# A change to a kernel

A Trainium2 kernel in raw Bass. Each change is traced through the code before it is run; then its result is given, and at the end why.

## The inputs

From the reference program:

~~~python
D_MODEL = 1024
BATCH = 1
SEQ = 512
DEPTH = 2
N_BRANCHES = 4
BRANCH_WIDTH = D_MODEL // 4
HEAD_DIM = 64
N_HEADS = BRANCH_WIDTH // HEAD_DIM
HGRN_CHUNK = 64
IDX_HEADS = 8
IDX_DIM = 32
TOPK_MAX = 256
Q_BLOCK = 128
ROPE_THETA = 10000.0
RWKV_W_LORA = 32
RWKV_A_LORA = 32
RWKV_V_LORA = 32
RWKV_G_LORA = 64
RWKV_COLS = 3 * BRANCH_WIDTH + RWKV_W_LORA + RWKV_A_LORA + RWKV_G_LORA
D_FF = 4 * D_MODEL
NORM_EPS = 1e-6
RWKV_GN_EPS = 64e-5
MASK_VALUE = -1e30
COL_SIZES = (
    BRANCH_WIDTH, BRANCH_WIDTH, BRANCH_WIDTH, BRANCH_WIDTH,
    BRANCH_WIDTH, BRANCH_WIDTH, BRANCH_WIDTH,
    IDX_HEADS * IDX_DIM, IDX_DIM, IDX_HEADS,
    RWKV_COLS,
    BRANCH_WIDTH, BRANCH_WIDTH, BRANCH_WIDTH, N_HEADS,
    N_BRANCHES * D_MODEL,
)
IN_COLS = sum(COL_SIZES)
kernel_name = 'hybrid_gated_hgrn2_dsa_rwkv7_fox'
F32 = jnp.float32
_drawn_inputs = setup_inputs
def setup_inputs(seed: int = 0) -> dict:
    key = jax.random.key(seed)
    ks = jax.random.split(key, 32)
    W = BRANCH_WIDTH
    def nrm(k, shape, scale):
        return scale * jax.random.normal(k, shape, F32)
    def gain(k, n):
        return 1.0 + nrm(k, (DEPTH, n), 0.02)
    return {
        'x': nrm(ks[0], (BATCH, SEQ, D_MODEL), 1.0),
        'norm_mix_pre': gain(ks[1], D_MODEL),
        'norm_mix_post': gain(ks[2], D_MODEL),
        'norm_mlp_pre': gain(ks[3], D_MODEL),
        'norm_mlp_post': gain(ks[4], D_MODEL),
        'w_in': nrm(ks[5], (DEPTH, D_MODEL, IN_COLS), D_MODEL ** -0.5),
        'w_branch': nrm(ks[6], (DEPTH, N_BRANCHES, W, D_MODEL), W ** -0.5),
        'w_out': nrm(ks[7], (DEPTH, D_MODEL, D_MODEL), D_MODEL ** -0.5),
        'hgrn_lb_logits': nrm(ks[8], (DEPTH, W), 1.0),
        'hgrn_norm_w': gain(ks[9], HEAD_DIM),
        'fox_f_bias': 2.0 + nrm(ks[10], (DEPTH, N_HEADS), 0.5),
        'rwkv_mu': jax.random.uniform(ks[11], (DEPTH, RWKV_COLS), F32),
        'rwkv_w0': -3.0 + nrm(ks[12], (DEPTH, W), 1.0),
        'rwkv_w2': nrm(ks[13], (DEPTH, RWKV_W_LORA, W), 0.5 * RWKV_W_LORA ** -0.5),
        'rwkv_a0': nrm(ks[14], (DEPTH, W), 0.5),
        'rwkv_a2': nrm(ks[15], (DEPTH, RWKV_A_LORA, W), RWKV_A_LORA ** -0.5),
        'rwkv_g2': nrm(ks[16], (DEPTH, RWKV_G_LORA, W), RWKV_G_LORA ** -0.5),
        'rwkv_k_k': 0.85 + nrm(ks[17], (DEPTH, W), 0.05),
        'rwkv_k_a': 1.0 + nrm(ks[18], (DEPTH, W), 0.05),
        'rwkv_r_k': nrm(ks[19], (DEPTH, N_HEADS, HEAD_DIM), 0.1),
        'rwkv_ln_w': gain(ks[20], W),
        'rwkv_ln_b': nrm(ks[21], (DEPTH, W), 0.02),
        'rwkv_v0': nrm(ks[22], (DEPTH - 1, W), 0.5),
        'rwkv_v1': nrm(ks[23], (DEPTH - 1, W, RWKV_V_LORA), W ** -0.5),
        'rwkv_v2': nrm(ks[24], (DEPTH - 1, RWKV_V_LORA, W), RWKV_V_LORA ** -0.5),
        'w_up': nrm(ks[25], (DEPTH, D_MODEL, D_FF), D_MODEL ** -0.5),
        'w_down': nrm(ks[26], (DEPTH, D_FF, D_MODEL), D_FF ** -0.5),
    }
def setup_inputs(seed=0):
    import zlib
    import numpy as np
    out = dict(_drawn_inputs(seed))
    spreads = {}
    factors = {'norm_mlp_pre': 2.72,
     'norm_mlp_post': 2.907,
     'hgrn_norm_w': 13.517,
     'rwkv_ln_w': 19.107,
     'rwkv_ln_b': 18.539,
     'norm_mix_post': 2.749,
     'fox_f_bias': 5.521,
     'rwkv_r_k': 4.058}
    for name, (base, spread) in spreads.items():
        noise = np.random.default_rng([zlib.crc32(name.encode()), seed]).standard_normal(out[name].shape)
        drawn = base * np.exp(spread * noise) if base else spread * noise
        out[name] = jnp.asarray(drawn.astype(out[name].dtype))
    for name, factor in factors.items():
        out[name] = (out[name] * factor).astype(out[name].dtype)
    return out
~~~

## The kernel

This version passes the check below. Parts that the changes do not touch are left out, as marked.

~~~python
import numpy as np
import concourse.bass as bass
from concourse import mybir
from contextlib import ExitStack
LAYERS, T, D = 2, 512, 1024
P = 128
KT = D // P
W = D // 4
HD = 64
H = W // HD
NT = T // P
FT = W // P
IH, IDIM, TOPK = 8, 32, min(256, T // 4)
# ... lines 14 to 19 left out
SLOTS, AHEAD = 4, 3
# ... lines 21 to 30 left out
UNIT = {name: (kind, "dve" if name in RAW[:3] else "act") for name, kind, _ in PROJ_A + PROJ_B + PROJ_C + PROJ_D}
UNIT.update({f"gate{n}": ("fm", "act") for n in range(4)}, out=("fm", "act"))
UNIT.update({f"branch{n}": ("br", "dve") for n in range(4)})
ORDER = [(name, 0, n) for name, _, n in PROJ_A + PROJ_B + PROJ_C]
ORDER += [("gate0", 0, 4), ("branch0", 0, 4), ("gate0", 4, 8), ("branch0", 4, 8), ("gate1", 0, 4)]
ORDER += [("branch1", 0, 4), ("gate1", 4, 8), ("branch1", 4, 8), ("dq", 0, 2), ("dk", 0, 2), ("gate2", 0, 3)]
ORDER += [("dv", 0, 2), ("gate2", 3, 4), ("branch2", 0, 4), ("gate2", 4, 8), ("branch2", 4, 8), ("gate3", 0, 4)]
ORDER += [("branch3", 0, 4), ("gate3", 4, 8), ("branch3", 4, 8), ("out", 0, KT)]
DENSE = [(name, i) + UNIT[name] for name, i0, i1 in ORDER for i in range(i0, i1)]
MLP0 = len(DENSE)
BANK0 = -MLP0 % 4
INDEX = {(n, i): k for k, (n, i, _, _) in enumerate(DENSE)}
# ... lines 43 to 45 left out
CHUNK_OF, FIRST_OF = [], []
for k, (name, i, kind, _) in enumerate(DENSE):
    if kind == "br" and i % 4:
        CHUNK_OF.append(CHUNK_OF[-1])
    else:
        CHUNK_OF.append(len(FIRST_OF))
# ... lines 52 to 56 left out
FREED_BY = [max(k for k in range(MLP0) if CHUNK_OF[k] == c) + (DENSE[FIRST_OF[c]][2:] == ("tm", "act") and DENSE[FIRST_OF[c]][1] == 0)
            for c in range(MLP_CHUNK0)] + list(range(MLP0, UNITS))
SKIPPED = (INDEX[("bq", 0)], INDEX[("bk", 0)])
assert (CHUNKS + len(SKIPPED)) % SLOTS == 0 and (MLP_CHUNK0 + len(SKIPPED)) % SLOTS == 0
SLOT = [(c + sum(CHUNK_OF[k] <= c for k in SKIPPED)) % SLOTS for c in range(CHUNKS + AHEAD + 1)]
LOADS = [SLOT[:CHUNKS].count(i) for i in range(SLOTS)]
LOADED = [SLOT[:c + 1].count(SLOT[c]) for c in range(CHUNKS)] + [LOADS[i] + 1 for i in range(AHEAD + 1)]
assert all(SLOT[CHUNK_OF[INDEX[(n, 0)]]] < SLOTS - 1 for n in ("ai", "bv", "dv"))
BEFORE = [max((b for b in range(c) if SLOT[b] == SLOT[c]), default=None) for c in range(CHUNKS)]
END, _n = [], 0
for _, _, kind, _ in DENSE:
    _n += FT if kind == "br" else KT
    END.append(_n)
def schedule():
    reach, taken, gated = {}, {}, {}
    at = 0
    def place(key, steps, limit):
        nonlocal at
        at = max(at, min(at + steps, END[INDEX[limit]]))
        reach[key], taken[key], gated[key] = at, at - TAKE_LAG, at - GATE_LAG
    def all_of(key, last):
        nonlocal at
        end = END[INDEX[last]]
        at = max(at, end)
        reach[key], taken[key], gated[key] = at, max(end, at - TAKE_LAG), max(end, at - GATE_LAG)
    all_of("A0", ("aq", 1))
    all_of("A", ("ag", 1))
    for lv in range(8):
        place(("a_level", lv), FILL["a_level"][lv], ("cl", 0))
    for c in range(NT + 1):
        place(("a_keys", c), FILL["a_keys"], ("cl", 0))
    for c in range(NT):
        place(("a_chunk", c), FILL["a_chunk"], ("cl", 0))
    for i in range(2):
        place(("a_norm", i), FILL["a_norm"], ("cl", 0))
    all_of("B", ("bv", 1))
    for r in range(7):
        place(("b_rope", r), FILL["b_rope"][r], ("branch0", KT - 1))
# ... lines 95 to 101 stand in the diff
        for n in range(2):
            place(("b_att", i, n), FILL["b_att"][n][i % 2], ("gate1", 3))
            taken[("b_att", i, n)] = held
    all_of("C", ("gate1", 3))
    place("c_start", FILL["c_start"], ("gate2", 2))
    for i in range(2):
        place(("c_prep", i), FILL["c_prep"][i], ("gate2", 2))
    for c in range(NT):
        for n in range(2):
            place(("c_mask", c, n), FILL["c_mask"], ("gate2", 2))
        for lv in range(1, 7):
            for n in range(2):
                place(("c_level", c, lv, n), FILL["c_level"][n], ("gate2", 2))
        for i in range(3):
            place(("c_out", c, i), FILL["c_out"][i], ("gate2", 2))
    for i in range(2):
        place(("c_norm", i), FILL["c_norm"], ("dv", 1))
    all_of("D", ("gate2", 3))
    for i in range(2):
        place(("d_prep", i), FILL["d_prep"], ("gate3", 3))
    taken[("d_prep", 1)] = at
    held = at
    for i in range(16):
        for n in range(2):
            place(("d_att", i, n), FILL["d_att"][n], ("gate3", 3))
# ... lines 127 to 131 left out
FILL = {"a_level": (8, 8, 8, 8, 8, 8, 8, 8), "a_keys": 2, "a_chunk": 2, "a_norm": 4, "b_rope": (8, 4, 4, 3, 3, 3, 3), "b_ix": 1, "b_topk": (5, 6),
# ... lines 133 to 144 left out
for name, n in (("ones", P), ("eps", 1), ("ident", P), ("blk", P), ("roth", P), ("roti", P), ("rep", P), ("reprot", P),
# ... lines 146 to 151 left out
def constants():
# ... lines 153 to 155 left out
    put("ident", (i == j) * 1.0)
# ... lines 157 to 190 left out
    def at(self, layer, k):
        return self.handle, layer * self.per_layer + k
    def up(self, times=1):
        self.count += times
        return self.handle, 1
def trunk_kernel(nc, x_in, wproj, wmerge, wrest, par_in, con_in, mask_in, rope_in, out):
# ... lines 197 to 201 left out
    with ctx:
# ... lines 203 to 205 left out
        def signal(name, per_layer):
            signals.append(Signal(ctx.enter_context(nc.semaphore(name)), name, per_layer))
            return signals[-1]
# ... lines 209 to 242 left out
        def C(name, lo=0, hi=P, n=P):
            return con[lo:hi, CC[name]:CC[name] + n]
# ... lines 245 to 248 left out
        def heads(ap):
            return ap.rearrange("p (h t) -> p h t", h=H)
        def over_heads(ap):
            return ap[:, None, :].to_broadcast([P, H, P])
# ... lines 253 to 260 left out
        def level(side, k):
            m = (side * len(LEVELS) + k) * P
            return over_heads(msk[:, m:m + P])
        def half(i):
            return slab[:, i // 2, (i % 2) * T:(i % 2 + 1) * T]
        c_halves = [half(i) for i in (24, 25, 26, 27, 28, 29, 31, 18, 19)]
        c_pairs = [slab[:, 12, :], slab[:, 13, :]]
        lora = par[:, NPAR:NPAR + 256]
        v1w = par[:, NPAR + 256:NPAR + 320].rearrange("p (t n) -> p t n", t=FT)
        v2w = par[0:32, NPAR + 320:NPAR + 576]
        once = ctx.enter_context(nc.semaphore("tables_loaded"))
        ones_loaded = ctx.enter_context(nc.semaphore("ones_loaded"))
        par_first = ctx.enter_context(nc.semaphore("params_first_loaded"))
        masks_loaded = ctx.enter_context(nc.semaphore("masks_loaded"))
        x_loaded = [ctx.enter_context(nc.semaphore(f"x_loaded_{i}")) for i in range(4)]
        masks_ready = ctx.enter_context(nc.semaphore("masks_ready"))
        cleared = ctx.enter_context(nc.semaphore("buffers_cleared"))
        carrier = ctx.enter_context(nc.semaphore("wait_carrier"))
        stored = ctx.enter_context(nc.semaphore("out_stored"))
        rope_in_ = signal("rope_loaded", 16)
        w_arrived = [ctx.enter_context(nc.semaphore(f"weights_arrived_{s}")) for s in range(SLOTS)]
        par_loaded = signal("params_loaded", 32)
        x_tiles = signal("x_updated", 2 * KT)
        dense_done = signal("dense_done", UNITS)
        w_hi_done = signal("weights_hi_ready", CHUNKS)
        w_split = signal("weights_split", CHUNKS)
        act_took = signal("act_took_dense", ACT0)
        dve_took = signal("dve_took_dense", DVE0 + 16 * QUARTERS)
        relu_done = signal("relu_ready", 8 * QUARTERS)
        hid_hi = signal("hidden_hi_ready", 8 * QUARTERS)
        dve_step = signal("dve_step", 175)
        act_step = signal("act_step", 7)
        squared = signal("squared", 4 * KT)
        sumsq = signal("sum_of_squares", 4)
        added = signal("squares_added", 2 * (KT - 2))
        xsummed = signal("x_squares_added", KT - 1)
        v_ready = signal("eps_term_ready", 1)
        rstd_done = signal("rstd_by_exp", 3)
        rstd_tr = signal("rstd_transposed", 1)
        rstd_col = signal("rstd_column_ready", 1)
        h_hi = signal("h_hi_ready", 2 * KT)
        h_ready = signal("h_ready", 2 * KT)
        h_raw = signal("h_normalized_raw", KT)
        h_norm_hi = signal("h_normalized_hi", KT)
        h_norm = signal("h_normalized", KT)
        a_prep = signal("a_gate_logit_ready", 1)
        a_ln = signal("a_log_gate_ready", 1)
        a_sig = signal("a_sigmoids_ready", 4)
        a_diff = signal("a_decay_exponents_ready", 7)
        a_exp = signal("a_decays_ready", 7)
        a_ops = signal("a_level_operands_ready", 8)
        a_kd = signal("a_key_exponents_ready", 1)
        a_kde = signal("a_key_decays_ready", 1)
        a_kops = signal("a_chunk_operands_ready", 1)
        a_sc = signal("a_scores_ready", 8 * NT)
        a_sc_used = signal("a_scores_taken", 8 * NT)
        a_tr = signal("a_keys_transposed", 4)
# ... lines 318 to 370 left out
        c_m = signal("c_pairwise_ready", 6 * NT)
        c_mu = signal("c_pairwise_masked", 6 * NT)
        c_x1 = signal("c_inverse_started", NT)
# ... lines 374 to 379 left out
        c_u = signal("c_solution_ready", NT)
# ... lines 381 to 400 left out
        def _(sp):
# ... lines 402 to 418 left out
            with sp.Fori(0, LAYERS) as layer:
                def rows(src, per_layer, at, n=1):
                    return src[bass.ds(sp.snap(layer * per_layer + at), n)]
                for c in range(SLOTS, MLP_CHUNK0):
                    name, i, kind, _ = DENSE[FIRST_OF[c]]
                    sp.wait_ge(*dense_done.at(layer, FREED_BY[BEFORE[c]] + 1))
                    if kind == "br":
# ... lines 426 to 446 left out
        def _(pe):
# ... lines 448 to 450 left out
            with pe.Fori(0, LAYERS) as L:
# ... lines 452 to 460 left out
                def begin(d):
                    name, i, kind, _ = DENSE[d]
                    c = CHUNK_OF[d]
                    if kind == "br":
# ... lines 465 to 467 left out
                    if kind == "tm" or d == 0:
                        c += i == 0
                    if d == FIRST_OF[CHUNK_OF[d]]:
# ... lines 471 to 474 left out
                def dense(place_):
                    for s_ in range(step[0], REACH[place_]):
                        d = sum(e <= s_ for e in END)
                        name, i, kind, _ = DENSE[d]
                        k = s_ - (END[d - 1] if d else 0)
                        c = CHUNK_OF[d]
                        src = u if name in RAW or name == "out" else hn
                        if k == 0:
                            begin(d)
                        if name == "bs":
                            pe.wait_ge(*h_norm.at(L, k + 1))
                        o_ = bank(d)
                        if kind == "tm":
                            tt = 2 * i + k // 4
                            pair = SLOT[c - i]
                            for k_ in (2 * (k % 4), 2 * (k % 4) + 1):
                                ins = product3(o_[:, (tt % 2) * W:(tt % 2 + 1) * W].rearrange("p (a n) -> p a n", a=2),
                                               [h[:, k_, tt * P:(tt + 1) * P] for h in src],
                                               [w[:, pair:pair + 2, k_ * P:(k_ + 1) * P] for w in wsp], k_ == 0, k_ == KT - 1)
                        elif kind == "br":
                            ins = product3(o_[:, :], weights(c, i % 4 * FT + k), [v[:, int(name[-1]) % 2, k, :] for v in y],
                                           k == 0, k == FT - 1)
                        else:
                            ins = product3(o_[:, :], weights(c, k), [v[:, k, :] for v in src], k == 0, k == KT - 1)
                        if s_ + 1 == END[d]:
                            ins.then_inc(*dense_done.up())
                    step[0] = REACH[place_]
                def enter():
                    begin(0)
                    begin(1)
                    for k in range(KT):
# ... lines 506 to 511 left out
                        ins = mm(ps[4][:, :], C("ones"), xsq[:, k, :], start=k == 0, stop=k == KT - 1)
                    ins.then_inc(*sumsq.up())
                    step[0] = END[1]
                def norm_total(j, b, first):
                    pe.wait_ge(*added.at(L, (j + 1) // 2 * (KT - 2)))
                    mm(ps[b][:, :], C("ones"), rstd[:, :], start=first, stop=False)
                    pe.wait_ge(*squared.at(L, (j + 1) * KT))
                    mm(ps[b][:, :], C("ones"), tmp[:, (KT - 1) % 4, :], start=False, stop=True).then_inc(*sumsq.up())
                def attention(which, q, k, v, pt):
                    base = 16 * which
                    def logits(p):
# ... lines 523 to 533 left out
                        if not last:
                            for side in range(2):
                                mm(ps[4 + side][:, b * P:n], C("ident"), C("cneg"), start=False, stop=True).then_inc(*at_lg.up())
                    def transposed(i):
# ... lines 538 to 540 left out
                        for j in range(i // H + 1):
                            ins = pe.transpose(ps[6][:, j * P:(j + 1) * P], S(6 + i % 4 // 2, i % 2)[:, j * P:(j + 1) * P],
                                               C("ident"))
# ... lines 544 to 558 left out
                    for p in range(8):
                        if p + 1 < 8:
                            logits(p + 1)
                        dense(("bd"[which] + "_att", 2 * p, 0))
                        transposed(2 * p)
                        dense(("bd"[which] + "_att", 2 * p, 1))
                        if p:
                            outputs(p - 1)
                        dense(("bd"[which] + "_att", 2 * p + 1, 0))
                        transposed(2 * p + 1)
                        dense(("bd"[which] + "_att", 2 * p + 1, 1))
# ... lines 570 to 582 left out
                dense("A0")
                pe.wait_ge(once, ONCE)
                pe.wait_ge(*rstd_done.at(L, 1))
                for tt in range(NT):
                    ins = pe.transpose(ps[7][:, tt * P:(tt + 1) * P], rstd[:, tt * P:(tt + 1) * P], C("ident"))
                ins.then_inc(*rstd_tr.up())
                dense("A")
                pe.wait_ge(*rstd_col.at(L, 1))
                E, k_ = S(5), S(1)
                for lv in range(8):
                    dense(("a_level", lv))
# ... lines 594 to 611 left out
                dense(("a_keys", 0))
                pe.wait_ge(*a_kops.at(L, 1))
                for c in range(NT):
# ... lines 615 to 618 left out
                    for t in range(FT):
                        ins = pe.transpose(ps[4][:, t * P:(t + 1) * P], S(19)[:, t, c * P:(c + 1) * P], C("ident"))
                    ins.then_inc(*a_tr.up())
                    dense(("a_keys", c + 1))
# ... lines 623 to 625 left out
                pe.wait_ge(*act_took.at(L, TAKEN_BY["act"][INDEX[("ai", 1)]]))
                for c in range(NT):
# ... lines 628 to 645 left out
                    dense(("a_chunk", c))
                dense(("a_norm", 0))
                pe.wait_ge(*a_sq.at(L, 2))
                for t in range(FT):
                    mm(ps[4 + t][:, :], C("blk"), S(19, t), start=True, stop=True).then_inc(*a_ss.up())
                dense(("a_norm", 1))
                dense("B")
                pe.wait_ge(*a_var.at(L, 1))
                pe.wait_ge(*act_took.at(L, TAKEN_BY["act"][INDEX[("bs", 0)]]))
                for tt in range(NT):
                    ins = pe.transpose(ps[7][:, tt * P:(tt + 1) * P], small[:, tt * P:(tt + 1) * P], C("ident"))
                ins.then_inc(*b_iwt.up())
                for r, (src, t, con_name) in enumerate(((8, 0, "roth"), (8, 1, "roth"), (9, 0, "roth"), (9, 1, "roth"),
                                                        (11, 0, "roti"), (11, 1, "roti"))):
                    if r >= 2:
                        pe.wait_ge(*b_rope.at(L, r - 1))
                    mm(ps[4 + r % 2][:, :], C(con_name), S(src, t), start=True, stop=True).then_inc(*b_rot.up())
                    dense(("b_rope", r))
                mm(ps[6][:, :], C("rep", 0, IDIM), small[0:IDIM, :], start=True, stop=True).then_inc(*b_rep.up())
                pe.wait_ge(*b_rope.at(L, 5))
                mm(ps[4][:, :], C("reprot", 0, IDIM), small[0:IDIM, :], start=True, stop=True).then_inc(*b_rot.up())
                dense(("b_rope", 6))
                pe.wait_ge(*b_rope.at(L, 7))
                pe.wait_ge(*b_iwc.at(L, 1))
                n_ix = 0
                for b in range(1, NT):
                    for t in range(2):
                        if n_ix:
                            pe.wait_ge(*b_relu.at(L, n_ix))
                        for j in range(4):
                            lo = j * IDIM
                            mm(ps[4 + j][:, 0:(b + 1) * P], S(11)[lo:lo + IDIM, t, b * P:(b + 1) * P],
                               S(0, 1)[lo:lo + IDIM, 0:(b + 1) * P], start=True, stop=True).then_inc(*b_ix.up())
                        n_ix += 4
                        dense(("b_ix", n_ix - 1))
                pe.wait_ge(*b_relu.at(L, n_ix))
                dense(("b_topk", TOPK // 8 - 1))
# ... lines 683 to 688 stand in the diff
                pe.wait_ge(*c_mix.at(L, 2))
# ... lines 690 to 696 stand in the diff
                pe.wait_ge(*c_vhc.at(L, 1))
                for t in range(FT):
                    mm(ps[6 + t][:, :], v2w[:, t * P:(t + 1) * P], S(11, 0)[0:32, :], start=True, stop=True)\
                        .then_inc(*c_vg.up())
                pe.wait_ge(*c_sg.at(L, 4))
                for t in range(FT):
                    pe.wait_ge(*c_sq.at(L, t + 1))
                    mm(ps[4 + t][:, :], C("blk"), S(5, t), start=True, stop=True).then_inc(*c_ss.up())
                dense(("c_prep", 0))
                for t in range(FT):
                    pe.wait_ge(*c_vgs.at(L, 2))
                    pe.wait_ge(*c_bsq.at(L, 1 + t))
                    mm(ps[6 + t][:, :], C("blk"), S(0, t), start=True, stop=True).then_inc(*c_ss.up())
                dense(("c_prep", 1))
                pe.wait_ge(*c_til.at(L, 1))
                n_tr = 0
                for src in (8, 5, 14):
                    for half in range(2):
                        if n_tr >= 4:
                            pe.wait_ge(*c_tru.at(L, n_tr - 3))
                        for cc in range(2):
                            for t in range(FT):
                                ins = pe.transpose(ps[4 + n_tr % 4][:, cc * 256 + t * P:cc * 256 + (t + 1) * P],
                                                   S(src)[:, t, (2 * half + cc) * P:(2 * half + cc + 1) * P], C("ident"))
# ... lines 721 to 725 left out
                LTm, MTm, RBm, RKm, X_, XT_, R_, *PPs = c_halves
                for c in range(NT):
                    cs = slice(c * P, (c + 1) * P)
                    for i, ops in ((0, ((BB, AA), (KK, AA))), (2, ((BB, RT), (KK, RT))), (4, ((AA, BB),))):
# ... lines 730 to 732 left out
                        if i >= 4:
                            dense(("c_mask", c, 0))
                            pe.wait_ge(*c_mu.at(L, 6 * c + 2))
                        for m, (a_, b_) in enumerate(ops):
                            for t in range(FT):
                                for side in range(2):
# ... lines 739 to 741 left out
                                    if m == len(ops) - 1 and t == FT - 1:
                                        ins.then_inc(*c_m.up())
                    dense(("c_mask", c, 1))
                    pe.wait_ge(*c_mu.at(L, 6 * c + 6))
                    pe.wait_ge(*c_x1.at(L, c + 1))
                    for lv in range(1, 7):
# ... lines 748 to 750 left out
                        for h in range(H):
                            hs, hh = slice(h * P, (h + 1) * P), slice(h * HD, (h + 1) * HD)
                            ins = mm(packed(ps[4][:, hh], n), LTm[:, hs], halves(X_[:, hs], n, 0), start=True, stop=True)
                        ins.then_inc(*c_pp.up())
                        dense(("c_level", c, lv, 0))
                        pe.wait_ge(*c_ppu.at(L, 6 * c + lv))
                        PP = PPs[lv % 2]
                        if lv < 6:
                            for h in range(H):
                                hs, hh = slice(h * P, (h + 1) * P), slice(h * HD, (h + 1) * HD)
                                ins = mm(packed(ps[5][:, hh], n), XT_[:, hs], halves(PP[:, hs], n, 0), start=True, stop=True)
                            ins.then_inc(*c_xx.up())
                        for h in range(H):
                            hs, hh = slice(h * P, (h + 1) * P), slice(h * HD, (h + 1) * HD)
                            ins = mm(packed(ps[6][:, hh], n), PP[:, hs], halves(XT_[:, hs], n, 1), start=True, stop=True)
                        ins.then_inc(*c_xx.up())
                        dense(("c_level", c, lv, 1))
# ... lines 768 to 778 left out
                    dense(("c_out", c, 0))
                    pe.wait_ge(*c_bu.at(L, c + 1))
                    pe.wait_ge(*c_xxu.at(L, 11 * c + 11))
                    for h in range(H):
                        hs = slice(h * HD, (h + 1) * HD)
                        ins = mm(ps[5][:, hs], XT_[:, h * P:(h + 1) * P], R_[:, hs], start=True, stop=True)
                    ins.then_inc(*c_u.up())
                    dense(("c_out", c, 1))
# ... lines 787 to 809 left out
                    dense(("c_out", c, 2))
                pe.wait_ge(*c_yu.at(L, NT))
                pe.wait_ge(*c_st.at(L, NT + 1))
                for t in range(FT):
                    mm(ps[4 + t][:, :], C("blk"), S(3, t), start=True, stop=True).then_inc(*c_mean.up())
                dense(("c_norm", 0))
                for t in range(FT):
# ... lines 817 to 819 left out
                    mm(ps[6 + t][:, :], C("blk"), S(5, t), start=True, stop=True).then_inc(*c_var.up())
                dense(("c_norm", 1))
# ... lines 822 to 825 left out
                dense("D")
                pe.wait_ge(*y_ready.at(L, 2))
                dense(("d_prep", 0))
# ... lines 829 to 832 left out
                dense(("d_prep", 1))
                pe.wait_ge(*d_bcu.at(L, H))
                pe.wait_ge(*act_took.at(L, TAKEN_BY["act"][INDEX[("dv", 1)]]))
                attention(1, S(10), S(11), slab[:, 12, :].rearrange("p (c n) -> p c n", c=NT), 8)
                dense("branches")
                outs = INDEX[("out", 0)]
                begin(outs)
                begin(outs + 1)
                for k in range(KT):
                    pe.wait_ge(*m_split.at(L, k + 1))
                    for d in (outs, outs + 1):
                        ins = product3(bank(d)[:, :], weights(CHUNK_OF[d], k), [v[:, k, :] for v in u], k == 0, k == KT - 1)
# ... lines 845 to 847 left out
                dense("rest")
# ... lines 849 to 872 left out
                def eps_term(j):
                    if j == 10:
                        pe.wait_ge(*xsummed.at(L, KT - 1))
                        mm(ps[4][:, :], C("ones"), xsq[:, 0, :], start=True, stop=True).then_inc(*sumsq.up())
                    if j == 12:
                        pe.wait_ge(*v_ready.at(L, 1))
                        mm(ps[5][:, :], C("ones"), xsq[:, 1, :], start=True, stop=False)
# ... lines 880 to 884 left out
        def _(act):
            fn = act.activation
            def link(ins, sig=act_step):
                ins.then_inc(*sig.up())
                act.wait_ge(*sig.at(L, sig.count))
# ... lines 890 to 903 left out
            with act.Fori(0, LAYERS) as L:
# ... lines 905 to 929 left out
                place = [0]
                def gate_free(n, m):
                    g = n * 2 + m // 4 - 1
                    if g >= 0:
# ... lines 934 to 936 left out
                        else:
                            act.wait_ge(*product.at(L, TAKEN_BY["dve"][INDEX[("branch0", m_)]]))
# ... lines 939 to 941 left out
                def take_steps(steps, split_steps=0):
                    while place[0] < MLP0 and END[place[0]] <= steps:
                        d = place[0]
                        name, i, kind, by = DENSE[d]
                        c = CHUNK_OF[d]
# ... lines 947 to 966 left out
                        place[0] += 1
                        split_to(place[0])
                    while split_at[0] < MLP0 and END[split_at[0]] <= split_steps:
                        split_to(split_at[0] + 1)
                def split_to(last):
                    for d in range(split_at[0], last):
                        c = CHUNK_OF[d]
                        if c and (d == FIRST_OF[c] if DENSE[d][2] == "br" else d + 1 == MLP0 or CHUNK_OF[d + 1] > c):
                            hi_part(c + AHEAD)
                    split_at[0] = max(split_at[0], last)
# ... lines 977 to 1015 left out
                def attn_out(which, b):
                    act.wait_ge(*at_pv.at(L, which * NT + b + 1))
                    if b == 0 and which:
                        act.wait_ge(*dense_done.at(L, INDEX[("branch1", KT - 1)] + 1))
                    fn(y[0][:, 1, :, b * P:(b + 1) * P], ps[7][:, b % 2 * 256:b % 2 * 256 + 256].rearrange("p (t n) -> p t n", t=FT),
                       ACT.Copy).then_inc(*y_hi.up())
                hi_part(AHEAD)
# ... lines 1023 to 1027 left out
                norm_rstd(1, bias=C("eps", n=1))
                act.wait_ge(*lb_in.at(L, 1))
                fn(col[:, 7, 0:4], col[:, 6, 0:4], ACT.Exp).then_inc(*lb_exp.up())
                take_steps(END[INDEX[("aq", 0)]])
# ... lines 1032 to 1037 left out
                for m in range(4):
                    norm_hi(m)
                    if m == 1:
                        split_to(INDEX[("ag", 0)] + 1)
                take_steps(END[INDEX[("ag", 0)]])
                for m in range(4, KT):
                    norm_hi(m)
                take_steps(END[INDEX[("ag", 1)]])
# ... lines 1046 to 1098 left out
                take(("b_topk", TOPK // 8 - 1))
# ... lines 1100 to 1103 left out
                    t = i_ % FT
                    fn(S(2 + i_ // FT, t), ps[b][:, :], ACT.Sigmoid, bias=pcol("w0" if i_ < FT else "a0", t)).then_inc(*c_sg.up())
                for i_ in range(3):
                    lora_taken(i_, 4 + i_)
                lora_taken(3, 4)
                act.wait_ge(*c_vh.at(L, 1))
                fn(S(11, 0)[0:32, :], ps[5][0:32, :], ACT.Copy).then_inc(*c_vhc.up())
                for t in range(FT):
                    fn(S(5, t), S(13, t), ACT.Square, scale=pcol("kk", t)).then_inc(*c_sq.up())
                for t in range(FT):
                    act.wait_ge(*c_vg.at(L, t + 1))
                    fn(S(6, t), ps[6 + t][:, :], ACT.Sigmoid, bias=pcol("v0", t)).then_inc(*c_vgs.up())
                take("C")
                for t in range(FT):
                    fn(S(4, t), S(13, t), ACT.Copy, scale=pcol("kk", t))
                act.wait_ge(*c_sg.at(L, 4))
                for t in range(FT):
                    ins = fn(S(0, t), S(3, t), ACT.Identity, scale=pcol("ka", t), bias=col[:, 5, 6 + t:7 + t])
                ins.then_inc(*c_kf.up())
                act.preload_act_table(ACT.Ln)
                act.wait_ge(*c_ex.at(L, 1))
                fade = float(np.exp(-0.5))
                fn(slab[:, 6, :], slab[:, 1, :], ACT.Exp, scale=-fade)
# ... lines 1127 to 1133 stand in the diff
                fn(v1st[:, :, :].rearrange("p t n -> p (t n)"), slab[:, 14, :], ACT.Copy)
                take("c_start")
                take(("c_prep", 0))
                take(("c_prep", 1))
                tmf = [slab[:, i, :] for i in (1, 2, 4)]
                for n_tr in range(6):
                    act.wait_ge(*c_tr.at(L, n_tr + 1))
                    fn(tmf[n_tr // 2][:, (n_tr % 2) * T:(n_tr % 2 + 1) * T], ps[4 + n_tr % 4][:, :], ACT.Copy)\
                        .then_inc(*c_tru.up())
                X_, XT_, R_ = c_halves[4:7]
                for c in range(NT):
                    take(("c_mask", c, 1))
                    for k_ in range(11):
                        act.wait_ge(*c_xx.at(L, 11 * c + k_ + 1))
                        n = LEVELS[k_ // 2 + 1]
                        tgt, bk, side = (X_, 5, 0) if k_ % 2 == 0 and k_ < 10 else (XT_, 6, 1)
                        fn(halves(tgt, n, side), packed(ps[bk][:, 0:256], n), ACT.Copy).then_inc(*c_xxu.up())
                        if k_ % 2 or k_ == 10:
                            take(("c_level", c, k_ // 2 + 1, 1))
                    act.wait_ge(*c_b.at(L, c + 1))
                    rhs_ = R_[:, 0:256].rearrange("p (t two v) -> p t two v", two=2, v=HD)
                    fn(rhs_[:, :, 0, :], ps[7][:, 0:P].rearrange("p (t v) -> p t v", v=HD), ACT.Copy)
                    fn(rhs_[:, :, 1, :], ps[4][:, 0:P].rearrange("p (t v) -> p t v", v=HD), ACT.Copy).then_inc(*c_bu.up())
                    take(("c_out", c, 0))
                    act.wait_ge(*c_u.at(L, c + 1))
# ... lines 1159 to 1178 left out
                fn(s5, s5, ACT.Ln, bias=C("ones", SM_F, SM_F + H, 1)).then_inc(*d_ln.up())
# ... lines 1180 to 1186 left out
                norm_rstd(2, bias=C("eps", n=1))
# ... lines 1188 to 1195 left out
                def split_ahead(q, j, times):
                    c = MLP_CHUNK0 + (j + AHEAD) % 16
                    s_ = (j + AHEAD) % SLOTS
                    assert SLOT[c] == s_
                    act.wait_ge(w_arrived[s_], L * (16 * LOADS[s_]) + q * 64 + 16 * (LOADED[c] + 4 * ((j + AHEAD) // 16)))
# ... lines 1201 to 1222 left out
        def _(pool):
            pool.memset(v1st[:, :, :], 0.0).then_inc(cleared, 1)
            for c in (1, 2):
                pool.wait_ge(w_hi_done.handle, c + 1)
                if c == 2:
                    pool.wait_ge(w_split.handle, 2)
                pool.tensor_tensor(wlo[:, c, :], wraw[:, c, :], whi[:, c, :].bitcast(f32), SUB).then_inc(w_split.handle, 1)
            with pool.Fori(0, LAYERS) as L:
                def lo_part(c):
                    pool.wait_ge(*w_hi_done.at(L, c + 1))
                    s_ = SLOT[c]
                    for n in range(4):
                        cs = slice(n * W, (n + 1) * W)
                        ins = pool.tensor_tensor(wlo[:, s_, cs], wraw[:, s_, cs], whi[:, s_, cs].bitcast(f32), SUB)
                    ins.then_inc(*w_split.up())
                def add_square(j, m):
                    first = j // 2 * (KT - 2)
                    pool.wait_ge(*squared.at(L, j * KT + m + 1))
                    if m > 1:
                        pool.wait_ge(*added.at(L, first + m - 1))
                    pool.tensor_tensor(rstd[:, :], rstd[:, :], tmp[:, m % 4, :], ADD).then_inc(*added.up())
                first_out = CHUNK_OF[INDEX[("out", 0)]]
                for c in range(AHEAD, MLP_CHUNK0 + AHEAD):
                    if 0 < c - AHEAD - first_out < KT - 1:
                        add_square(1, c - AHEAD - first_out)
# ... lines 1248 to 1254 stand in the diff
                pool.sem_inc(carrier, 1)
                pool.memset(acc[:, :, :], 0.0).then_inc(*acc0.up())
                def lo_ahead(q, j, times):
                    s_ = (j + AHEAD) % SLOTS
                    pool.wait_ge(*w_hi_done.at(L, q * 16 + (MLP_CHUNK0 + j + AHEAD + 1)))
                    for n in range(4):
                        cs = slice(n * W, (n + 1) * W)
                        ins = pool.tensor_tensor(wlo[:, s_, cs], wraw[:, s_, cs], whi[:, s_, cs].bitcast(f32), SUB)
                    ins.then_inc(*w_split.up(times))
                with pool.Fori(0, QUARTERS - 1) as q:
                    for j in range(16):
                        lo_ahead(q, j, QUARTERS - 1)
                for j in range(16):
                    lo_ahead(QUARTERS - 1, j, 1)
                    if j < KT - 1:
                        if j:
                            pool.wait_ge(*xsummed.at(L, j))
                        pool.tensor_tensor(xsq[:, 0, :], xsq[:, 0, :], xsq[:, j + 1, :], ADD).then_inc(*xsummed.up())
                    if j >= 10:
                        add_square(3, j - 9)
        @block.vector
        def _(dve):
            tt, ts, stt = dve.tensor_tensor, dve.tensor_scalar, dve.scalar_tensor_tensor
            def link(ins, sig=dve_step):
                ins.then_inc(*sig.up())
                dve.wait_ge(*sig.at(L, sig.count))
# ... lines 1281 to 1297 left out
            with dve.Fori(0, LAYERS) as L:
                def carry_wait():
                    dve.sem_inc(carrier, 1)
# ... lines 1301 to 1307 left out
                def residual_enter(j, src, gain, part, split_gain, first):
                    dve.wait_ge(*rstd_done.at(L, j))
                    base = dve_step.count
                    def add(m):
                        dve.wait_ge(*dve_step.at(L, base + m + 1))
# ... lines 1313 to 1317 left out
                    for m in range(KT + 2):
                        if m < KT:
                            stt(src[:, m, :], src[:, m, :], pcol(gain, m), rstd[:, :], MUL, MUL).then_inc(*dve_step.up())
# ... lines 1321 to 1327 left out
                place = [0]
                def gated(place_):
                    gated_to(GATED_TO[place_])
                def gated_to(steps):
                    while place[0] < MLP0 and END[place[0]] <= steps:
                        d = place[0]
                        name, m, kind, _ = DENSE[d]
                        if kind == "br":
                            n, g_ = int(name[-1]), tmp[:, m % 4, :]
                            dve.wait_ge(*dense_done.at(L, d + 1))
                            dve.wait_ge(*act_took.at(L, TAKEN_BY["act"][INDEX[(f"gate{n}", m)]]))
# ... lines 1339 to 1341 left out
                        place[0] += 1
# ... lines 1343 to 1347 left out
                def taken_raw(name, i):
                    d = INDEX[(name, i)]
# ... lines 1350 to 1381 left out
                for m in range(KT):
# ... lines 1383 to 1385 left out
                    if m == 3:
                        taken_raw("ag", 0)
                        dve.wait_ge(*a_ln.at(L, 1))
                        for t in range(FT):
                            carry_wait()
# ... lines 1391 to 1412 left out
                for lv in range(8):
                    for c in range(NT):
                        dve.wait_ge(*a_sc.at(L, lv * NT + c + 1))
                        if lv == 0:
                            tt(heads(AT[c]), heads(ps[4 + c][:, :]), over_heads(C("ident")), MUL).then_inc(*a_sc_used.up())
                        else:
                            carry_wait()
                            n_ = LEVELS[lv - 1]
                            dve.copy_predicated(halves(AT[c], n_, 1).rearrange("p (h b) n -> p h b n", h=H),
# ... lines 1422 to 1449 left out
                dve.wait_ge(*act_took.at(L, TAKEN_BY["act"][INDEX[("bv", 1)]]))
# ... lines 1451 to 1469 left out
                for b in range(1, NT):
# ... lines 1471 to 1482 left out
                    link(tt(sc[:, b * P:n], sc[:, b * P:n], C("cneg"), ADD))
                for r in range(TOPK // 8):
                    for b in range(1, NT):
                        n = (b + 1) * P
                        sc = scores(b)
                        carry_wait()
                        ins = dve.max(col[:, b, :], sc)
                    link(ins)
                    gated_to(GATED_TO[("b_topk", r)] - 2)
                    carry_wait()
# ... lines 1493 to 1497 left out
                    gated(("b_topk", r))
# ... lines 1499 to 1511 left out
                def softmax(which, bias, between=()):
# ... lines 1513 to 1524 left out
                    def masked(i):
# ... lines 1526 to 1531 left out
                        carry_wait()
# ... lines 1533 to 1550 left out
                dve.wait_ge(*act_took.at(L, TAKEN_BY["act"][INDEX[("cl", 0)]]))
                softmax(0, lambda b, h, n: C("cneg") if b == 0 else scores(b), ((3, 15, 1), (2, 14, 2), (1, 13, 2), (0, 12, 2)))
                dve.wait_ge(*c_sg.at(L, 2))
                for t in range(FT):
                    carry_wait()
# ... lines 1556 to 1570 left out
                link(stt(slab[:, 7, :], slab[:, 6, :], pcol("flag"), slab[:, 7, :], MUL, MUL))
                link(tt(slab[:, 14, :], slab[:, 14, :], slab[:, 7, :], ADD), c_ex)
                dve.wait_ge(*c_ss.at(L, 2))
                for t in range(FT):
                    ins = ts(S(5, t), ps[4 + t][:, :], 1e-24, None, ALU.max)
                ins.then_inc(*c_kkv.up())
                dve.wait_ge(*c_kf.at(L, 1))
                link(tt(slab[:, 13, :], slab[:, 13, :], slab[:, 0, :], MUL))
                for t in range(FT):
                    stt(S(0, t), S(12, t), pcol("rk", t), S(13, t), MUL, MUL).then_inc(*c_bsq.up())
                gated(("c_prep", 0))
                dve.wait_ge(*c_exd.at(L, 1))
                tt(slab[:, 6, :], slab[:, 6, :], slab[:, 12, :], MUL)
                dve.wait_ge(*c_kkr.at(L, 1))
                link(tt(slab[:, 4, :], slab[:, 4, :], slab[:, 5, :], MUL))
                link(tt(slab[:, 3, :], slab[:, 3, :], slab[:, 4, :], MUL))
                stt(slab[:, 7, :], slab[:, 7, :], -1.0, slab[:, 4, :], MUL, MUL)
                link(tt(slab[:, 5, :], slab[:, 8, :], slab[:, 3, :], MUL))
                dve.wait_ge(*c_ss.at(L, 4))
                for t in range(FT):
                    tt(S(0, t), ps[6 + t][:, :], S(14, t), MUL)
                link(tt(slab[:, 8, :], slab[:, 8, :], slab[:, 13, :], MUL), c_til)
                link(dve.memset(st[:, :, :], 0.0), c_st)
# ... lines 1594 to 1607 stand in the diff
                            pair = c_pairs[i // 2].rearrange("p (m t two n) -> p m t two n", m=2, two=2, n=P)
                            mask = C("slt" if i < 2 else "sle")[:, None, None, :].to_broadcast([P, 2, FT, P])
                            ins = tt(pair[:, :, :, i % 2, :], ps[4 + i][:, :].rearrange("p (m t n) -> p m t n", m=2, n=P),
                                     mask, MUL)
                        else:
                            carry_wait()
                            m0 = len(LEVELS) * P
# ... lines 1615 to 1623 stand in the diff
                        n = LEVELS[lv]
                        dve.copy_predicated(halves(PPs[lv % 2], n, 0).rearrange("p (h b) n -> p h b n", h=H),
                                            level_half(1, lv, n, 0), packed(ps[4][:, 0:256], n)
                                            .rearrange("p (h b) n -> p h b n", h=H)).then_inc(*c_ppu.up())
# ... lines 1628 to 1633 stand in the diff
                    link(ins)
                    for t in range(FT):
                        ins = ts(st[:, t, :], st[:, t, :], col[:, 3, t * NT + c:t * NT + c + 1], None, MUL)
                    link(ins, c_st)
                    gated(("c_out", c, 2))
                dve.wait_ge(*c_mean.at(L, 2))
                for t in range(FT):
                    ins = stt(S(3, t), ps[4 + t][:, :], -1.0 / HD, S(3, t), MUL, ADD)
                link(ins, c_cen)
                dve.wait_ge(*c_var.at(L, 2))
                for t in range(FT):
                    ins = ts(S(5, t), ps[6 + t][:, :], 1.0 / HD, GN_EPS, MUL, ADD)
                ins.then_inc(*c_vv.up())
                dve.wait_ge(*c_rr.at(L, 1))
                link(tt(slab[:, 3, :], slab[:, 3, :], slab[:, 5, :], MUL))
                for t in range(FT):
                    ins = ts(S(3, t), S(3, t), pcol("lnw", t), pcol("lnb", t), MUL, ADD)
                link(ins)
                link(tt(slab[:, 3, :], slab[:, 3, :], slab[:, 0, :], ADD))
                dve.wait_ge(*c_g.at(L, 2))
                for t in range(FT):
                    ins = tt(S(3, t), ps[4 + t][:, :], S(3, t), MUL)
                link(ins)
                gated("D")
                dve.wait_ge(*dense_done.at(L, INDEX[("branch0", KT - 1)] + 1))
# ... lines 1659 to 1663 left out
                gated_to(END[INDEX[("branch2", 1)]])
                dve.wait_ge(*d_ln.at(L, 1))
                link(tt(t5, t5, f_, SUB))
                carry_wait()
                dve.tensor_tensor_scan(c5, C("ones", SM_F, SM_F + H, P)[:, 0:1].to_broadcast([H, T]), t5, 0.0, MUL, ADD)\
# ... lines 1669 to 1678 left out
                carry_wait()
# ... lines 1680 to 1757 left out
def kernel(**inputs):
# ... lines 1759 to 1767 left out
    args = [nc.dram_tensor(k, v.shape, mybir.dt.from_np(v.dtype), kind="ExternalInput").ap() for k, v in arrays.items()]
    args.append(nc.dram_tensor("out", (P, KT * T), mybir.dt.float32, kind="ExternalOutput").ap())
# ... lines 1770 to 1773 left out
~~~

## The check

Each version is built for the chip and then run in the instruction-level simulator with its race detector on. The run must end, and the outputs must be finite and agree with the reference within bounds. A version can fail by a data race, a semaphore race, a deadlock, NaN or inf, wrong values, a read of memory that it has not written, or a refusal by the build. The simulator fills memory that was never written with NaN and refuses most reads of bytes that still belong to an earlier tile.

## Change 1, to the kernel above

~~~diff
--- before.py
+++ after.py
@@ -95,7 +95,7 @@
     for i in range(3 * IH):
         place(("b_ix", i), FILL["b_ix"], ("branch0", KT - 1))
     for r in range(TOPK // 8):
-        place(("b_topk", r), FILL["b_topk"][r // 8] + 4 * (r == TOPK // 8 - 1), ("gate1", 3))
+        place(("b_topk", r), FILL["b_topk"][r // 8] + 2 * (r == TOPK // 8 - 1), ("gate1", 3))
     taken[("b_topk", TOPK // 8 - 1)] = at
     held = at
     for i in range(16):
@@ -683,6 +683,7 @@
                 attention(0, S(8), S(9), slab[:, 10, :].rearrange("p (c n) -> p c n", c=NT), 0)
                 pe.wait_ge(*at_pt.at(L, 16))
                 lora_out(2, 6)
+                dense("C")
                 pe.wait_ge(*c_sg.at(L, 1))
                 lora_out(3, 4)
                 pe.wait_ge(*c_sg.at(L, 2))
@@ -690,7 +691,6 @@
                 for t in range(FT):
                     ins = mm(ps[5][0:32, :], v1w[:, t, :], S(14, t), start=t == 0, stop=t == 1)
                 ins.then_inc(*c_vh.up())
-                dense("C")
                 dense("c_start")
                 pe.wait_ge(*at_o.at(L, NT))
                 pe.wait_ge(*c_sg.at(L, 3))
@@ -1127,7 +1127,7 @@
                 fn(slab[:, 8, :], slab[:, 1, :], ACT.Exp, scale=fade)
                 fn(slab[:, 7, :], slab[:, 2, :], ACT.Exp, scale=-fade)
                 fn(col[:, 3, :], col[:, 4, :], ACT.Exp, scale=-fade).then_inc(*c_exd.up())
-                split_to(INDEX[("branch1", 3)] + 1)
+                split_to(INDEX[("gate1", 4)] + 1)
                 act.wait_ge(*c_kkv.at(L, 1))
                 link(fn(slab[:, 5, :], slab[:, 5, :], ACT.Ln))
                 fn(slab[:, 5, :], slab[:, 5, :], ACT.Exp, scale=-0.5).then_inc(*c_kkr.up())
@@ -1248,7 +1248,7 @@
                     lo_part(c)
                     for d in range(MLP0):
                         name, m, kind, _ = DENSE[d]
-                        if kind == "br" and name != "branch0" and CHUNK_OF[d] == c - AHEAD:
+                        if kind == "br" and name != "branch0" and CHUNK_OF[d] == c - AHEAD - ((name, m // 4) == ("branch1", 0)):
                             pool.wait_ge(*product.at(L, TAKEN_BY["dve"][d]))
                             pool.tensor_tensor(acc[:, m, :], acc[:, m, :], tmp[:, m % 4, :], ADD).then_inc(*merged.up())
                 pool.wait_ge(*m_split.at(L, KT))
@@ -1594,14 +1594,13 @@
                 gated(("c_prep", 1))
                 LTm, MTm, RBm, RKm, X_, XT_, R_, *PPs = c_halves
                 dve.wait_ge(*c_tru.at(L, 6))
+                dve.tensor_copy(heads(X_), over_heads(C("ident")))
+                dve.tensor_copy(heads(XT_), over_heads(C("ident")))
                 link(dve.tensor_copy(heads(PPs[1]), over_heads(C("ident"))))
                 for c in range(NT):
                     def by_parity(ap, par):
                         return ap.rearrange("p (t two n) -> p t two n", two=2, n=P)[:, :, par, :]
                     gated(("c_mask", c, 0))
-                    dve.wait_ge(*c_m.at(L, 6 * c + 1))
-                    dve.tensor_copy(heads(X_), over_heads(C("ident")))
-                    link(dve.tensor_copy(heads(XT_), over_heads(C("ident"))))
                     for i in range(6):
                         dve.wait_ge(*c_m.at(L, 6 * c + i + 1))
                         if i < 4:
@@ -1615,9 +1614,10 @@
                             ins = dve.copy_predicated(by_parity(X_, i % 2), msk[:, m0:m0 + P][:, None, :].to_broadcast([P, FT, P]),
                                                       ps[i][:, 0:256].rearrange("p (t n) -> p t n", n=P))
                         ins.then_inc(*c_mu.up())
-                    dve.wait_ge(*c_mu.at(L, 6 * c + 2))
-                    carry_wait()
-                    dve.copy_predicated(heads(XT_), level(0, 0), heads(LTm)).then_inc(*c_x1.up())
+                        if i == 3:
+                            dve.wait_ge(*c_mu.at(L, 6 * c + 2))
+                            carry_wait()
+                            dve.copy_predicated(heads(XT_), level(0, 0), heads(LTm)).then_inc(*c_x1.up())
                     for lv in range(1, 7):
                         dve.wait_ge(*c_pp.at(L, 6 * c + lv))
                         carry_wait()
@@ -1628,6 +1628,10 @@
                         link(dve.tensor_copy(heads(PPs[(lv + 1) % 2]), over_heads(C("ident"))))
                         gated(("c_level", c, lv, 1))
                     gated(("c_out", c, 1))
+                    if c + 1 < NT:
+                        dve.tensor_copy(heads(X_), over_heads(C("ident")))
+                        dve.wait_ge(*c_u.at(L, c + 1))
+                        dve.tensor_copy(heads(XT_), over_heads(C("ident")))
                     dve.wait_ge(*c_s.at(L, c + 1))
                     for t in range(FT):
                         ins = tt(st[:, t, :], st[:, t, :], ps[7][:, t * HD:(t + 1) * HD], ADD)
~~~

### Trace

**Step 1. Hunks in order.**
- `schedule`: the last `b_topk` place gets +2 steps, not +4. This lowers REACH, `taken` and `gated` of that place, and `held`.
- PE: `dense("C")` moves from after `c_vh` to before `pe.wait_ge(*c_sg.at(L, 1))`. It uses banks ps[0..3].
- ACT: `split_to` now ends after `gate1` 4, not `branch1` 3. One more `hi_part` runs early (whi, `w_hi_done`).
- Pool: the merge of `branch1` m=0..3 moves one chunk later (`product`, `merged`, acc, tmp).
- DVE: identity copies into X_ and XT_ move to before the chunk loop and to each chunk's end. The explicit wait on `c_m` 6c+1 goes, and a wait on `c_u` c+1 is added.
- DVE: the XT_ predicated copy and `c_x1` move from after i=5 to after i=3.

**Step 2. Less top-k fill.** The last r is 15, since TOPK is 128. Its fill goes from 6+4 to 6+2, still capped at the end of `gate1` 3. `all_of("C", ("gate1", 3))` sets `at` to that end again, so every later place starts at the same step. What shifts is PE's dense reach before and during attention, and the step limit up to which ACT takes units there, because `taken[("b_topk", 15)] = at` and `held = at`.

With four banks, unit d needs unit d-4 consumed. `gate1` 0..3 follow `branch0` 4..7, which DVE takes. The `gate1` units themselves need no ACT take before C ends. `branch0` 4..7 do need `gate0` 4..7 taken. Whether two fewer steps cross that boundary depends on the unit counts of PROJ_A, PROJ_B and PROJ_C, which are left out. No printed line shows a crossing.

**Step 3. Earlier `dense("C")`.** Can PE now block on a bank whose taker waits for `lora_out(3, 4)` or `c_vh`? On ACT the order is `take(("b_topk", 15))`, lora takes, `c_vh`, `c_vg`, then `take("C")`. In the old code `dense("C")` already stood before the `c_vg` matmuls, so ACT's `take("C")` came after it in both versions. The move passes over `lora_out(3, 4)` and the `c_vh` matmuls, and the printed ACT code takes no dense unit between those.

On DVE the next printed wait after softmax is `c_sg` 2. The first two `lora_taken` calls feed that from banks 4 and 5, and PE issues `lora_out(2, 6)` before the moved call. The fourth sigmoid is not needed there. Lines 1556 to 1570 are left out. PSUM is disjoint: dense work is in ps[0..3] and the LoRA results are in 4..6.

**Step 4. ACT `split_to` and the Pool shift.** Let cb be the chunk of `branch1` 0..3; `gate1` 4 is chunk cb+1. Old Pool order: `lo_part(cb+3)`, then four merges. New order: `lo_part(cb+3)`, `lo_part(cb+4)`, then four merges at c = cb+4, since c - 3 - 1 = cb. Chunk cb+1 holds no branch, so the `merged` order stays m=0..3 and then 4..7, and no merge is lost or doubled.

A cycle is conceivable. Taking `gate1` 4 calls `gate_free(1, 4)`, which must protect the tmp slot that the m=0 merge reads. That merge now stands behind `lo_part(cb+4)`, which waits `w_hi_done` for cb+5. `split_to` normally issues `hi_part(cb+4)` only after `gate1` 4 is taken. That alone would hang. The new `split_to(INDEX[("gate1", 4)] + 1)` issues it first: for d = `gate1` 4, `CHUNK_OF[d + 1] > c` holds, so `hi_part(cb+4)` runs there. `take("C")` stops at `gate1` 3 and `take("c_start")` follows the split, so the split precedes the take. `split_at` prevents a second issue.

**Step 5. What `hi_part(cb+4)` itself needs.** Chunk cb+4 uses the slot of cb. SP loads it after `dense_done.at(layer, FREED_BY[BEFORE[c]] + 1)`, so after `branch1` 3. ACT therefore stands before `c_kkr` until PE finishes `branch1` 3. PE's next need of something behind `c_kkr` is `pe.wait_ge(*c_til.at(L, 1))`. Before it come `dense("c_start")`, `dense(("c_prep", 0))` and `dense(("c_prep", 1))`, whose `c_bsq`, `c_vgs` and `c_sq` inputs ACT and DVE give before the split.

`branch1` 0..3 is 4 x FT = 8 steps past C. Those three places must add at least 8. Their FILL values are left out, so this closes only conditionally. Their banks are the `gate1` 0..3 banks. Weights of chunk cb were split at `gate1` 1, and Pool reaches `lo_part(cb)` earlier with no new wait.

**Step 6. First identity copies.** X_ is half(28) and XT_ is half(29): both halves of slab 14. Who still reads slab 14? PE transposes it as the third source, groups 5 and 6 of `c_tr`. ACT copies it to v1st before its `c_tru` loop. DVE waits `c_tru` 6, which follows both; the Trainium skill (PSUM page) gives ScalarE's queue as strict FIFO. DVE's own read in `tt(S(0, t), ps[6 + t][:, :], S(14, t), MUL)` is followed by links. The old `c_m` wait added no printed reader. The link on the PPs[1] copy makes the identities complete before their use at i=3 and i=4.

**Step 7. Chunk-end copies.** For c=0, X_ is last read by PE at lv=6, into ps[4], ending in `c_pp` 6. DVE waited that in its lv=6 trip. ACT's last X_ write is k_=8, the operand of that same matmul; PE's wait for it is in lines 748 to 750, left out. So X_ may be rewritten before `c_u`.

XT_ is written by ACT at k_=10 and read by the `c_u` matmul behind `c_xxu` 11c+11. DVE waits `c_u` 1 before rewriting it. Trips c=1 and c=2 repeat this with `c_pp` 12 and 18 and `c_u` 2 and 3. At c=3 the guard skips, and the next layer starts with the pre-loop copies.

Could U be stored in X_ or XT_? Lines 787 to 809 and 1159 to 1178 are left out; the printed code puts the right-hand side in R_, half(31), slab 15. No printed later read of XT_ exists.

**Step 8. Do the copies finish before DVE reads them?** The skill (VectorE page) warns that DRAIN does not make a same-engine read safe. After the chunk-end copies, `link(ins)` on a later `st` op waits that op's completion, and another link on `c_st` follows. VectorE is strict FIFO, so both copies are complete.

**Step 9. `c_x1` after i=3.** i=0 and i=1 write both parities of LTm (first half of slab 12). `c_mu` 6c+2 covers them, and `carry_wait()` precedes the copy. PE's fifth and sixth `c_m` groups need only `c_mu` 6c+2, so no cycle arises. PE reads XT_ after both `c_mu` 6c+6 and `c_x1` c+1. The removed `c_m` 6c+1 wait is repeated at i=0.

**Step 10. Weighing.** The dangerous pair is the later merge and the earlier split; they match, and either alone would hang. The riskiest new access is the XT_ rewrite at the chunk end, closed by `dve.wait_ge(*c_u.at(L, c + 1))`. Residual doubt is a hang if `c_start` plus `c_prep` fill falls short of 8 steps, or a race if U lies in X_. The printed lines show neither. The forecast is that it passes.

Verdict before the run: it passes the check (chance of passing: 73 in 100).

### Result

The version deadlocked.

~~~text
DeadlockException: Deadlock detected!
simulate(): machine quiescent with 13 timeline(s) still parked — deadlock:
  Core 0: DVE waits for an instruction of its own.
  The program has branches, so an instruction said to be still to come may never run.
  Core 0: DVE is stuck at I-12959 (TensorTensor, kernel.py:1360): dve_step (Sem126) is 172 and must be >= 176. DVE I-12953 (TensorTensor, kernel.py:1359) adds 1 on each pass of its loop, and DVE is stuck in that loop at I-12959; 170 more instructions would add to it.
  Core 0: ACT is stuck at I-8439 (Activation, kernel.py:1030): bound_logits_ready (Sem163) is 1 and must
~~~

## Trying a fix

DVE waits at I-12959 for `dve_step` 176; it stands at 172, and 170 more instructions of that loop would add to it. The ACT line ends mid-sentence.
`at` returns `layer * self.per_layer + k`, and `signal("dve_step", 175)` fixes the stride. In the old code `link(dve.tensor_copy(heads(XT_), over_heads(C("ident"))))` ran once per chunk, four times a layer. The hunk that moved the copies dropped that `link`, and none of the new XT_ copies has one, so a layer adds 175 - 4 = 171. The second layer's first wait asks for 175 + 1 = 176 and gets 171 + 1 = 172.
The stride must be 171. Restoring four links would also balance, but brings back waits the change removed. No other printed signal's count changed.

~~~diff
--- before.py
+++ after.py
@@ -289,5 +289,5 @@
         relu_done = signal("relu_ready", 8 * QUARTERS)
         hid_hi = signal("hidden_hi_ready", 8 * QUARTERS)
-        dve_step = signal("dve_step", 175)
+        dve_step = signal("dve_step", 171)
         act_step = signal("act_step", 7)
         squared = signal("squared", 4 * KT)
~~~

With stride 171 the first wait of the second layer asks for 172, the value the message shows, and later counts follow. DVE got through the whole first layer, so the moved `dense("C")`, the split and the Pool merge did not hang there. The unlinked identity copies are completed by the later `link` calls. The remaining risk is a race at X_ or XT_ through a left-out line, or wrong values; both look unlikely. Chance of passing: 90 in 100.

The patched version passed the check.

The passing run confirms the cause: the base and the increments agree at 171. It shows no hang or race from the moved `dense("C")`, the split, the Pool merge or the unlinked copies, though no hunk was run alone and the patched version was not run on a chip. The patch cures the fault, gives up no part of the change and adds no wait.

## Why change 1 failed

The deciding rule comes from the code, with the message confirming it: a hand-written `per_layer` has to equal the increments of one pass, because `at` multiplies it by the layer. Layer 0 cannot show a mismatch, since its base is 0. In the kernel before the change the four links made 175 right. A chip would hang too: the wait cannot be met, and the Trainium skill's page on debugging hangs names unsatisfiable semaphore waits as a cause.

The trace in hindsight. Step 1 read the DVE hunk incompletely. It recorded that "The explicit wait on `c_m` 6c+1 goes" but not that the linked XT_ copy was replaced by unlinked ones. Steps 6 to 9 did not make this good, though the buffer orders they argue are not what failed. Step 6 cited the PPs[1] link and step 8 relied on later links for completion, yet neither compared the number of links with `signal("dve_step", 175)`. Both used a link only as an order between neighbours.

`at`, `up`, `link` with its default `sig=dve_step`, the 175, NT and LAYERS = 2 are all printed, so the mismatch could be found before the run. Steps 7 and 9 counted `c_pp`, `c_u` and `c_mu` within one layer; following `dve_step` into layer 1 would have exposed it.

Step 10 wrongly forecast a pass, and it looked for the risk in the merge, the split and the XT_ rewrite, none of which the printed part of the message names. It also says of the later merge and the earlier split that "either alone would hang". Step 4 argues this only for the later merge, and the printed lines show no hang from the earlier split alone: by step 5 that split waits for `branch1` 3, which does not depend on where Pool does the merges. Its residual doubts, a `c_start` plus `c_prep` shortfall and U in X_, did not show in the patched version, which has the same lines.

To carry over. When a change adds or removes a call that increments a semaphore whose per-layer total is written by hand, recount the increments per layer against that constant and check the first wait of the second layer.
